# A change to a kernel

A Trainium2 kernel in raw Bass. Each change is traced through the code before it is run; then its result is given, and at the end why.

## The inputs

From the reference program:

~~~python
D_MODEL = 1024
BATCH = 1
SEQ = 512
DEPTH = 2
DEC_BATCH = 8
DEC_SEQ = 8
PAST_LEN = 4096
PAGE_SIZE = 128
N_MIXERS = 2
N_LAYERS_A = (DEPTH + 1) // 2
N_LAYERS_B = DEPTH // 2
PLE_DIM = 256
CONV_W = 4
D_RNN = 1536
N_BLOCKS_A = 6
BLOCK_A = D_RNN // N_BLOCKS_A
LRU_C = 8.0
INNER_M = 2 * D_MODEL
N_HEADS_M = 4
HEAD_DIM_M = INNER_M // N_HEADS_M
QKV_BLOCK = 4
N_QKV_BLOCKS = INNER_M // QKV_BLOCK
CHUNK_M = 64
D_FF = ((8 * D_MODEL + 3 * 256 - 1) // (3 * 256)) * 256
EPS = 1e-6
kernel_name = "hybrid_rglru_mlstm_decoder_step"
~~~

The reference program's inputs, by name, type and shape:

~~~text
x_prompt: float32 [1, 512, 1024]
x_sample: float32 [8, 8, 1024]
state_rglru_conv: float32 [1, 8, 3, 1536]
state_rglru_h: float32 [1, 8, 1536]
state_mlstm_conv: float32 [1, 8, 3, 2048]
state_mlstm_C: float32 [1, 8, 4, 512, 512]
state_mlstm_n: float32 [1, 8, 4, 512]
state_mlstm_m: float32 [1, 8, 4]
p_prompt: float32 [2, 1, 512, 256]
p_sample: float32 [2, 8, 8, 256]
norm_mix: float32 [2, 1024]
norm_ffn: float32 [2, 1024]
norm_final: float32 [1024]
rg_w_in: float32 [1, 1024, 3072]
rg_conv_w: float32 [1, 4, 1536]
rg_conv_b: float32 [1, 1536]
rg_w_r: float32 [1, 6, 256, 256]
rg_b_r: float32 [1, 1536]
rg_w_i: float32 [1, 6, 256, 256]
rg_b_i: float32 [1, 1536]
rg_lambda: float32 [1, 1536]
rg_w_out: float32 [1, 1536, 1024]
ml_w_in: float32 [1, 1024, 4096]
ml_conv_w: float32 [1, 4, 2048]
ml_conv_b: float32 [1, 2048]
ml_w_q: float32 [1, 512, 4, 4]
ml_w_k: float32 [1, 512, 4, 4]
ml_w_v: float32 [1, 512, 4, 4]
ml_w_gates: float32 [1, 6144, 8]
ml_b_gates: float32 [1, 8]
ml_norm: float32 [1, 2048]
ml_w_out: float32 [1, 2048, 1024]
ffn_w_up: float32 [2, 1024, 5632]
ffn_w_down: float32 [2, 2816, 1024]
ple_w_proj: float32 [2, 256, 1024]
ple_w_gate: float32 [2, 1024, 1024]
ple_b_gate: float32 [2, 1024]
~~~

## The kernel

This version passes the check below. Parts that the changes do not touch are left out, as marked.

~~~python
import itertools
from contextlib import ExitStack, contextmanager
import concourse.bass as bass
from concourse import mybir
F32 = mybir.dt.float32
F32R = mybir.dt.float32r
ALU = mybir.AluOpType
ACT = mybir.ActivationFunctionType
ds = bass.ds
P = 128
D_MODEL, SEQ, DEC_B, DEC_S = 1024, 512, 8, 8
N_STOK = DEC_B * DEC_S
GROUP_T = N_STOK // 2
T = SEQ + N_STOK
HALF_T = T // 2
# ... lines 16 to 19 left out
CX, CR, CI, CF = D_MODEL // P, D_RNN // P, INNER // P, D_FF // P
# ... lines 21 to 34 left out
HALVES = 2 * UNITS * HEADS
FORMS = {"11": (0, 0, 0), "12": (0, 1, 0), "22": (0, 1, 1), "s3": (0, 0, 1), "s1": (1, 0, 0), "s2": (1, 1, 0), "s4": (1, 2, 0)}
PRODUCTS = [("11", "x11"), ("12", "x21"), ("s2", "t2"), ("s3", "t3"), ("s1", "t1"), ("s4", "x22"), ("22", "t4")]
T_FORMS = ("t1", "t2", "t3", "t4")
UP_JOBS = [(g, j) for g, (_, gn) in enumerate(GROUPS) for j in range(gn // 2)]
FFN_SLABS = sum(8 * (gn // 2) + 4 * (gn // 2) for _, gn in GROUPS)
# ... lines 41 to 47 stand in the diff
SUM_SLABS = {seven_first(layer, g, j) + k + 1 for layer in range(2) for g, j in SEVEN_JOBS for k in range(4)}
LAYER_SUM_SLABS = 4 * len(SEVEN_JOBS)
SEVEN_STARTS = [(0, 1, 2, 3, 4, 5, 6, 7), (0, 5, 6, 7, 4, 1, 2, 3), (0, 5, 6, 7, 4, 2, 3, 1)]
DOWN_BANKS = [((0, 5, 6, 7), (1, 2, 3, 4)), ((0, 5, 6, 7), (1, 2, 3, 4)), ((0, 1, 2, 3), (4, 5, 6, 7))]
def seven_number(layer, g, j):
# ... lines 53 to 59 stand in the diff
STATES_STORED = [16 * (1 + len(range(slot, HALVES, CSLOTS))) for slot in range(CSLOTS)]
UNIT_BANKS = (4, 5, 6, 7)
VECS_LOADED = 16 * 7
ROWS_LOADED = 16 * 8
STATE_JOBS = 2
RG_N = 6
# ... lines 66 to 79 left out
def head_order(h):
    tail = [("u2", UNIT_BANKS), ("ds", (1,)), ("pv2", (2,)), ("n0", (0,)), ("u3", UNIT_BANKS), ("pv3", (3,)), ("den", (2,)),
            ("u4", UNIT_BANKS), ("cp0", (3,)), ("u5", UNIT_BANKS), ("cp1", (1,)), ("hp", (2,)), ("u6", UNIT_BANKS), ("cn", (3,))] \
        + [("next qs", (2,)), ("next ks", (3,))] * (h + 1 < HEADS) \
        + [("cp2", (1,)), ("n1", (0,)), ("u7", UNIT_BANKS), ("cp3", (1,)), ("nt", (2,))]
    if h == 0:
        return [("v0", (4,)), ("v1", (5,)), ("v2", (6,)), ("v3", (7,)), ("v4", (0,)), ("qt", UNIT_BANKS), ("gates", (2, 3)),
                ("qs", (1,)), ("gate_rows", (2, 3)), ("kt", UNIT_BANKS), ("ks", (0,)), ("vs", (4, 5)), ("sc0", (2,)), ("st", (6, 7)), ("sc13", (3,)),
                ("cols", (0,)), ("sel0", (1,)), ("sel2", (0,)), ("sc2s", (1,)), ("u0", UNIT_BANKS),
                ("r0", (2,)), ("r1", (3,)), ("r2", (1,)), ("r3", (2,)), ("pv0", (3,)), ("u1", UNIT_BANKS), ("pv1", (1,))] \
            + [(name, {"ds": (2,), "pv2": (3,), "pv3": (1,), "den": (3,), "cp0": (1,), "hp": (3,), "cp1": (2,), "cp2": (2,), "cn": (1,),
                       "next qs": (3,), "next ks": (1,)}.get(name, banks)) for name, banks in tail]
# ... lines 92 to 94 left out
PIECES = [(h + {"hn": -1, "next qs": 1, "next ks": 1}.get(name, 0), name.split()[-1], banks)
          for h in range(HEADS) for name, banks in head_order(h)] + [(HEADS - 1, "hn", (4,))]
BANKS = {(h, name): banks for h, name, banks in PIECES}
DONE = {(h, name): i + 1 for i, (h, name, _) in enumerate(PIECES)}
DIAG_USED = [max(DONE[h, name] for name in ("v4", "qt", "qs", "kt", "ks", "vs")) for h in range(HEADS)]
def at(h, name):
    return BANKS[h, name][0]
FREED = {(h, name, b): sum(b in banks for _, _, banks in PIECES[:i + 1])
         for i, (h, name, own) in enumerate(PIECES) for b in own}
PROBS_AT = [0, 512, 896, 1152, 1280]
TOKEN_TILES = [(i * P, min(P, T - i * P)) for i in range(-(-T // P))]
# ... lines 106 to 133 left out
def hybrid_trunk(nc, I, O):
    ctx = ExitStack()
    with ctx:
        def sb_in(stack, name, shape, dt=F32):
            return stack.enter_context(nc.sbuf_tensor(name, shape, dt))
# ... lines 139 to 152 left out
        X = sb("X", [P, CX, T])
# ... lines 154 to 158 left out
        VECS1 = sb("VECS1", [P, P])
# ... lines 160 to 182 left out
        def above(stack, name, kb):
            sb_in(stack, name, [P, kb * 256])
        kb36 = [P, CX, T]
        with ExitStack() as pw:
# ... lines 187 to 189 left out
        with ExitStack() as pc:
            C_HALVES = sb_in(pc, "C_HALVES", [P, CSLOTS, 2, HD])
        with ExitStack() as pr:
            above(pr, "weightsr", 24 + 36 + 36 + 36)
# ... lines 194 to 201 left out
        with ExitStack() as p1:
            above(p1, "weights1", 24)
# ... lines 204 to 206 left out
            GATE = sb_in(p1, "GATE", [P, 2, T])
            GATED = sb_in(p1, "GATED", [P, 2, T])
# ... lines 209 to 212 left out
            ML_ROWS = sb_in(p1, "ML_ROWS", [27, INNER])
            N_ROWS = sb_in(p1, "N_ROWS", [P, 2, P])
        with ExitStack() as p7:
            above(p7, "weights7", 24 + 108 + 9 + 9)
            SUM_RAW = sb_in(p7, "SUM_RAW", [P, 4, 3, P])
            SUM_HI = sb_in(p7, "SUM_HI", [P, 4, 3, P], F32R)
# ... lines 219 to 224 stand in the diff
            Y_HI, Y_LO = sb_in(p0, "Y_HI", [P, CR, T], F32R), sb_in(p0, "Y_LO", [P, CR, T], F32R)
            XB_PAD = sb_in(p0, "XB_PAD", [P, 2, WPAD + 1])
            XC_PADS = [sb_in(p0, f"XC_PAD{i}", [P, 2, WPAD + 1]) for i in range(2)]
            XC_HI, XC_LO = sb_in(p0, "XC_HI", [P, 2, T], F32R), sb_in(p0, "XC_LO", [P, 2, T], F32R)
            GELU_T = sb_in(p0, "GELU_T", [P, 2, T])
# ... lines 230 to 238 left out
        with ExitStack() as pl:
            above(pl, "weightsl", 24 + 36)
# ... lines 241 to 245 left out
        with ExitStack() as pj:
            above(pj, "weightsj", 24 + 36)
            P_PROJ = sb_in(pj, "P_PROJ", [P, CX, T])
        P_HI, P_LO = G_HI[:, CX - 2:CX, :], G_LO[:, CX - 2:CX, :]
        with ExitStack() as pf:
            above(pf, "weightsf", 24 + 70)
            Y_ROWS = sb_in(pf, "Y_ROWS", [P, len(TOKEN_TILES), D_MODEL])
        with ExitStack() as p2:
            above(p2, "weights2", 24)
# ... lines 255 to 257 left out
            with ExitStack() as p2a:
                above(p2a, "inputs2", 36)
# ... lines 260 to 284 left out
        EXP_NEG_M, DEN, SCALE_F = SQUARE_SUM[:, 0, :], SQUARE_SUM[:, 1, :], SQUARES[:, 1, :]
# ... lines 286 to 323 left out
        gate_scaled, up_out = sem("gate_scaled"), sem("up_out")
        y_scaled, t_raw, t_hi, t_ready = sem("y_scaled"), sem("t_raw"), sem("t_hi"), sem("t_ready")
        p_loaded, pt_hi, pt_ready = sem("p_loaded"), sem("pt_hi"), sem("pt_ready")
        stored, y_stored, y_tile = sem("stored"), sem("y_stored"), [sem(f"y_tile{i}") for i in range(len(TOKEN_TILES))]
# ... lines 328 to 351 left out
        def pair4(t):
            return t.rearrange("p m (h n) -> p (m h) n", h=2)
# ... lines 354 to 377 left out
        def _(sp):
# ... lines 379 to 458 left out
            def ffn(layer):
                up, down = I["ffn_w_up"][layer], I["ffn_w_down"][layer]
                for g, (g0, gn) in enumerate(GROUPS):
# ... lines 462 to 469 left out
                    ks = gn // 2
# ... lines 471 to 570 left out
            for dst, src in ((O["rg_conv_s"].rearrange("l b t d -> (l b t) d"), RG_ROWS[0:24, :]),
# ... lines 572 to 578 left out
                sp.dma_start(dst, src).then_inc(stored, 16)
            ffn(1)
            ple(1)
            with nc.allow_non_contiguous_dma(reason="m, 36 numbers"):
                sp.dma_start(O["ml_m_p"].rearrange("l b h -> h (l b)"), M_OUT[:, 0:1]).then_inc(stored, 16)
                sp.dma_start(O["ml_m_s"].rearrange("l b h -> h (l b)"), M_OUT[:, 1:1 + DEC_B]).then_inc(stored, 16)
# ... lines 585 to 588 left out
            sp.wait_ge(stored, 16 * 10)
# ... lines 590 to 595 left out
        def _(pool):
# ... lines 597 to 793 left out
            def key_tokens(h):
                bank = at(h, "ks")
                pool.wait_ge(bank_freed[bank], FREED[h, "ks", bank])
# ... lines 797 to 843 left out
        def _(act):
# ... lines 845 to 853 left out
            def split_hi():
                n = slabs.adv()
                if isinstance(n, int) and n > TOTAL:
                    return
                s = phase[0] % 4
                phase[0] += 1
                if isinstance(n, int) and n in SUM_SLABS:
                    raw_t[s].adv()
                    act.wait_ge(sums_ready, summed.adv() // 2 + 1)
                    act.wait_ge(slab_used, n - 4 + 2 * RING)
                    act.activation(W_HI[:, s], W_RAW[:, s], ACT.Copy)
                    act.activation(SUM_HI[:, s], SUM_RAW[:, s], ACT.Copy).then_inc(hi_ready, 1)
                    return
                act.wait_ge(raw_loaded[s], raw_t[s].adv())
                stand_alone(act)
                act.wait_ge(slab_used, n - 4 + 2 * RING)
                stand_alone(act)
                act.activation(W_HI[:, s], W_RAW[:, s], ACT.Copy).then_inc(hi_ready, 1)
            def split_per(n):
                return {slabs: n, **{t: n // 4 for t in raw_t}}
            def prep(c0, gain, hi, norm=True):
                act.wait_ge(x_ready, xr.adv())
                stand_alone(act)
                for m in range(2):
                    if gain is None:
                        ins = act.activation(hi[:, ds(c0 + m, 1), :], X[:, ds(c0 + m, 1), :], ACT.Copy)
                    else:
                        ins = act.activation(hi[:, ds(c0 + m, 1), :], X[:, ds(c0 + m, 1), :], ACT.Copy,
                                             scale=VECS1[:, ds(gain + c0 + m, 1)])
                ins.then_inc(xn_hi, 1)
                if norm:
# ... lines 885 to 888 left out
                    act.activation(SQUARES[:, :, :], X[:, ds(c0, 2), :], ACT.Square).then_inc(sq_ready, 1)
            def std(s):
                uses[s].adv()
                act.wait_ge(misc_done, misc.adv() + FIRST)
                act.activation(RSTD[:, :].rearrange("p (h n) -> p h n", h=2), ps[:, 4 * s:4 * s + 2, 0:HALF_T], ACT.Sqrt,
                               bias=EPS_COL[:, :], scale=1.0 / D_MODEL).then_inc(psum_freed[s], 1)
# ... lines 895 to 918 left out
            for m in range(4):
                prep(2 * m, G_MIX, A_HI, norm=False)
                split_hi()
            act.activation(RSTD_COLS[:, 0:4], RSTD_COLS[:, 0:4], ACT.Sqrt, bias=EPS_COL[:, :], scale=1.0 / D_MODEL)
            act.activation(RSTD_COLS[0:N_STOK, 4:5], RSTD_COLS[0:N_STOK, 4:5], ACT.Sqrt, bias=EPS_COL[0:N_STOK, :], scale=1.0 / D_MODEL)\
                .then_inc(rms_ready, 1)
            link(act.activation(LAM8[:, 0, :], VECS1[:, C_LAM:C_LAM + CR], ACT.Abs))
            act.activation(LAM8[:, 1, :], LAM8[:, 0, :], ACT.Exp, scale=-1.0).then_inc(lam_e, 1)
# ... lines 927 to 929 left out
            for k in range(4):
                split_hi()
            psum_base = [u.now() for u in uses]
            def xc_split(s):
# ... lines 934 to 937 left out
                act.activation(XC_HI[:, :, 0:SEQ], x[:, :, 0:SEQ], ACT.Copy)
                act.activation(XC_HI[:, :, SEQ:T].rearrange("p m (b t) -> p m b t", b=DEC_B),
                               x[:, :, XB0:XB0 + DEC_B * SEG].rearrange("p m (b t) -> p m b t", b=DEC_B)[:, :, :, 0:DEC_S],
                               ACT.Copy).then_inc(xc_hi, 1)
# ... lines 942 to 944 left out
            def gate_r(b, end, slot):
                act.wait_ge(slab_used, end + 2 * RING)
                for m in range(2):
                    ins = act.activation(R_GATE[:, m].rearrange("p (h n) -> p h n", h=2), psv[:, slot, m, :, 0:HALF_T],
                                         ACT.Sigmoid, bias=VECS1[:, C_BR + 2 * b + m:C_BR + 2 * b + m + 1])
                ins.then_inc(psum_freed[slot], 1)
            def gate_i(b, end, slot):
                act.wait_ge(slab_used, end + 2 * RING)
                act.wait_ge(scan_done, b + FIRST)
                for m in range(2):
                    ins = act.activation(I_GATE[:, m].rearrange("p (h n) -> p h n", h=2), psv[:, slot, m, :, 0:HALF_T],
                                         ACT.Sigmoid, bias=VECS1[:, C_BI + 2 * b + m:C_BI + 2 * b + m + 1])
                ins.then_inc(psum_freed[slot], 1)
            def decays(b, r_slot, r_done):
                act.wait_ge(psum_freed[r_slot], psum_base[r_slot] + r_done)
                for m in range(2):
                    c = 2 * b + m
                    ins = act.activation(TANH_T[:, m, :], R_GATE[:, m, :], ACT.Tanh, scale=LAM8[:, 0, c:c + 1])
                ins.then_inc(s_ready, 1)
            def exps(b):
                for m in range(2):
                    c = 2 * b + m
                    act.activation(A_SQUARE[:, m, :], R_GATE[:, m, :], ACT.Exp, scale=LAM8[:, 2, c:c + 1])
                    act.activation(A_PAD[:, m, 0:SEQ], R_GATE[:, m, 0:SEQ], ACT.Exp, scale=LAM8[:, 1, c:c + 1])
                    ins = act.activation(
                        A_PAD[:, m, SEQ:WSCAN].rearrange("p (b t) -> p b t", b=DEC_B)[:, :, 1:HSEG],
                        R_GATE[:, m, SEQ:T].rearrange("p (b t) -> p b t", b=DEC_B), ACT.Exp, scale=LAM8[:, 1, c:c + 1])
# ... lines 972 to 975 left out
            def y_split(b):
                act.wait_ge(y_ready, b + 1)
                act.activation(Y_HI[:, 2 * b:2 * b + 2, :], Y_F32[:, :, :], ACT.Copy).then_inc(y_hi, 1)
            xc_split(0)
            for k in range(4):
                split_hi()
            for s in range(1, RG_N):
                n = rg_slabs(s)
                split_hi()
                split_hi()
                gelu(s - 1)
                split_hi()
                split_hi()
                gate_r(s - 1, n + 5, 1)
                split_hi()
                gate_i(s - 1, n + 6, 0)
                split_hi()
# ... lines 993 to 995 left out
                split_hi()
                root(s - 1)
                split_hi()
                split_hi()
                split_hi()
# ... lines 1001 to 1006 left out
            split_hi()
            split_hi()
            y_split(RG_N - 2)
            exps(RG_N - 1)
            for k in range(3):
                split_hi()
            gelu(RG_N - 1)
            split_hi()
            root(RG_N - 1)
            split_hi()
            split_hi()
# ... lines 1018 to 1023 left out
            for m in range(4):
                for k in range(OUT_AHEAD[m]):
                    split_hi()
                jobs.adv(6)
                uses[m % 2].adv()
                prep(2 * m, G_FFN, A_HI)
# ... lines 1030 to 1040 stand in the diff
                act.activation(FIRST_PRODUCT[:, :], ps[:, seven_banks(g, j)[0][0], 0:HALF_T], ACT.Copy).then_inc(first_out, 1)
            def ffn(layer, gain, last_out, gh):
# ... lines 1043 to 1055 stand in the diff
                        else:
                            act.wait_ge(psum_freed[0], uses[0].adv())
                            uses[1].adv()
# ... lines 1059 to 1064 stand in the diff
                    ks = gn // 2
                    lastg = g == len(GROUPS) - 1
                    if lastg:
                        act.wait_ge(misc_done, misc.adv() + FIRST)
                        act.activation(P_HI[:, :, 0:SEQ], ps[:, 0:4:2, 0:SEQ], ACT.Copy)
                        act.activation(P_HI[:, :, SEQ:T], ps[:, 1:4:2, 0:N_STOK], ACT.Copy).then_inc(pt_hi, 1)
                        uses[0].adv()
                    for m in range(4):
                        for k in range(ks):
                            split_hi()
                        jobs.adv(ks)
# ... lines 1076 to 1078 left out
            def project(P_PROJ):
                for m in range(4):
                    split_hi()
# ... lines 1082 to 1084 left out
                    act.activation(pair4(P_PROJ[:, 2 * m:2 * m + 2, :]), psum4(s), ACT.Copy).then_inc(psum_freed[s], 1)
            def gate(s, c, bias):
                return act.activation(GATE[:, c].rearrange("p (h n) -> p h n", h=2), psv[:, s, c, :, 0:HALF_T], ACT.Sigmoid,
                                      bias=VECS2[:, ds(bias, 1)])
            def ple(P_PROJ, gain, dst, acc0):
                project(P_PROJ)
                act.wait_ge(acc_clear, acc0)
                with loop(act, 2, {**split_per(8), jobs: 8, uses[0]: 1, uses[1]: 1, xr: 2, sq_t: 2}) as j:
                    for m in range(2):
                        for k in range(3):
                            split_hi()
# ... lines 1096 to 1104 left out
                        split_hi()
                        prep(4 * j + 2 * m, gain, dst)
# ... lines 1107 to 1112 left out
            def last_ple(P_PROJ):
                project(P_PROJ)
                act.wait_ge(x_ready, xr.now())
                for m in range(4):
                    for k in range(4):
                        split_hi()
                    s = (m + 1) % 2
                    if m == 3:
# ... lines 1121 to 1125 left out
                        for i, (t0, n) in enumerate(TOKEN_TILES):
# ... lines 1127 to 1139 left out
                for i, (t0, n) in enumerate(TOKEN_TILES):
# ... lines 1141 to 1143 left out
                act.activation(RSTD_COLS[:, 0:5], ROW_TOTAL, ACT.Sqrt, bias=EPS_COL[:, :], scale=1.0 / D_MODEL).then_inc(last_root, 1)
                act.wait_ge(last_rstd, 1)
                for i, c0 in ((0, 4 * P), (2, 0), (4, 4 * P)):
                    n = TOKEN_TILES[i][1]
                    act.wait_ge(gained, 9 + i)
                    act.activation(Y_ROWS[0:n, i, c0:], Y_ROWS[0:n, i, c0:], ACT.Copy, scale=RSTD_COLS[0:n, i:i + 1]).then_inc(y_tile[i], 1)
            ffn(0, G_FFN, A_HI, G_HI)
            ple(P_PROJ, G_MIX + 8, B_HI, 3)
            def ml_pads(n):
                if n:
                    act.wait_ge(conv_done, RG_N + n + FIRST)
                act.activation(XM_PAD[:, :, XB0:XB0 + DEC_B * SEG].rearrange("p m (b t) -> p m b t", b=DEC_B)[:, :, :, 0:TAIL],
                               ML_CONV_IN[:, 2 * n:2 * n + 2, :].rearrange("p m (b t) -> p m b t", b=DEC_B), ACT.Copy).then_inc(pads_ready, 1)
            def value(h, i):
                n, bank = TOKEN_TILES[i][1], at(h, f"v{i}")
                act.wait_ge(piece_done, DONE[h, f"v{i}"])
                act.activation(V_ROWS[0:n, i, :], ps[0:n, bank, :], ACT.Copy).then_inc(bank_freed[bank], 1)
            ml_pads(0)
            for n in range(8):
                m = n % 2
                if n == 0:
                    for k in range(4):
                        split_hi()
                elif n < 7:
                    split_hi()
                    split_hi()
# ... lines 1170 to 1173 left out
                act.activation(mp, XM_PAD[:, :, TAIL:XB0], ACT.Copy)
                act.activation(ms, samples[:, :, :, TAIL:SEG], ACT.Copy).then_inc(xm_copied, 1)
                act.activation(ML_CONV_OUT[:, 2 * n:2 * n + 2, 0:24].rearrange("p m (b t) -> p m b t", b=DEC_B), samples[:, :, :, DEC_S:SEG], ACT.Copy)
                act.activation(ML_CONV_OUT[:, 2 * n:2 * n + 2, 24:27], XM_PAD[:, :, XB0 - TAIL:XB0], ACT.Copy).then_inc(tails_out, 1)
                if n < 6:
                    split_hi()
                    split_hi()
# ... lines 1181 to 1190 left out
            def query(h, c):
                bank = BANKS[h, "qt"][c]
                act.wait_ge(piece_done, DONE[h, "qt"])
                act.activation(Q_T[:, c, 0:SEQ], ps[:, bank, :], ACT.Copy).then_inc(bank_freed[bank], 1)
            def sample_columns(h, name, t):
                bank = at(h, name)
                act.wait_ge(piece_done, DONE[h, name])
                act.activation(t[:, :, SEQ:T], ps[:, bank, 0:4 * N_STOK].rearrange("p (c t) -> p c t", c=4), ACT.Copy)\
                    .then_inc(bank_freed[bank], 1)
            def value_stack(h):
# ... lines 1201 to 1203 left out
                for g in range(2):
                    ins = act.activation(V_STACK[:, g, :], ps[:, b0 + g, :], ACT.Copy, scale=V_NEG[:, g, h:h + 1])
# ... lines 1206 to 1212 left out
            def exps_(h):
                act.wait_ge(e_ready, h + 1)
                act.activation(PROBS[:, :], PROBS[:, :], ACT.Exp, scale=-1.0)
                act.activation(own_probs[h % 2], own_probs[h % 2], ACT.Exp, scale=-1.0).then_inc(exp_done, 1)
# ... lines 1217 to 1222 left out
            def prompt_values(h, v):
                bank = at(h, f"pv{v}")
                act.wait_ge(piece_done, DONE[h, f"pv{v}"])
                act.activation(XC[:, 4 * h + v, 0:SEQ], ps[:, bank, :], ACT.Copy).then_inc(bank_freed[bank], 1)
            def sample_values(h, g):
                act.wait_ge(piece_done, DONE[h, f"n{g}"])
                act.activation(NUM_ROWS[:, g, :], ps[:, 0, :], ACT.Copy).then_inc(bank_freed[0], 1)
# ... lines 1230 to 1232 left out
            def prompt_state(h, kc):
# ... lines 1234 to 1237 left out
                act.activation(C_PROMPT[:, kc, :], ps[:, bank, :], ACT.Copy).then_inc(bank_freed[bank], 1)
# ... lines 1239 to 1242 left out
            def square_denominators(h):
# ... lines 1244 to 1246 left out
                act.activation(SCALE_F, DEN, ACT.Square, scale=EPS ** 0.5).then_inc(den_squared, 1)
            def prompt_normaliser(h):
                bank = at(h, "cn")
                act.wait_ge(piece_done, DONE[h, "cn"])
                act.activation(N_PROMPT[:, h, :], ps[:, bank, 0:4], ACT.Copy).then_inc(bank_freed[bank], 1)
# ... lines 1252 to 1268 left out
            for hf in range(2):
                act.activation(SUMS[:, hf * HALF_T:hf * HALF_T + HALF_T], ps[:, 2 + hf, 0:HALF_T], ACT.Copy).then_inc(bank_freed[2 + hf], 1)
# ... lines 1271 to 1278 left out
            act.wait_ge(bank_freed[bank], FREED[0, "ks", bank])
# ... lines 1280 to 1344 left out
            for g in range(2):
# ... lines 1346 to 1349 left out
                with loop(act, 2, {**split_per(8), jobs: 8, uses[0]: 1, uses[1]: 1, blk: 2}) as j:
                    for m in range(2):
# ... lines 1352 to 1357 left out
                        act.activation(GATE[:, :, :], GATE[:, :, :], ACT.Sigmoid).then_inc(silu_done, 1)
                        act.wait_ge(y_ready, b)
                        stand_alone(act)
                        act.activation(B_HI[:, ds(4 * j + 2 * m, 2), :], GATED[:, :, :], ACT.Copy).then_inc(y_hi, 1)
# ... lines 1362 to 1378 left out
        def _(dve):
# ... lines 1380 to 1440 left out
            dve.tensor_copy(VECS1[:, :], ps[:, 4, 0:P]).then_inc(psum_freed[1], 1)
# ... lines 1442 to 1478 left out
            def rg_conv(s):
# ... lines 1480 to 1484 left out
                conv(XB_PAD, XC_PADS[s % 2], 2 * s, VECS1, C_RCW, C_RCB, CR)
# ... lines 1486 to 1495 left out
            def rg_gate(s, end):
# ... lines 1497 to 1500 left out
                elif s:
# ... lines 1502 to 1554 left out
            link(dve.tensor_scalar(z, VECS1[:, C_LAM:C_LAM + CR], -1.0, 0.0, ALU.mult, ALU.max))
# ... lines 1556 to 1596 left out
            def add_to_x(n_slabs, s, c0, ready):
                dve.wait_ge(slab_used, jobs.adv(n_slabs) + 2 * RING)
                xx = pair4(X[:, ds(c0, 2), :])
# ... lines 1600 to 1603 left out
                    dve.nop().then_inc(x_ready, 1)
            for m in range(4):
                add_to_x(OUT_SLABS[m], m % 2, 2 * m, True)
                xn_lo(2 * m, G_FFN, A_HI, A_LO)
                add_squares_of_x(2)
            rstd(1)
# ... lines 1610 to 1621 stand in the diff
                n = seven_first(layer, g, j)
                for k in (s, s + 1):
                    dve.wait_ge(raw_loaded[k], 16 * (n // 4 + 1))
                w = W_RAW[:, s:s + 2]
                w11, w21, w12, w22 = w[:, :, 0, 0:P], w[:, :, 0, P:2 * P], w[:, :, 1, 0:P], w[:, :, 1, P:2 * P]
                s1, s2, s4 = (SUM_RAW[:, s:s + 2, i, :] for i in range(3))
# ... lines 1628 to 1635 left out
            def combine(layer, g, j):
                q = seven_number(layer, g, j)
                (_, p2, p6, p7, p5, p3, p4), _ = seven_banks(g, j)
                c = pair4(GATE[:, :, :])
# ... lines 1640 to 1654 left out
                dve.tensor_tensor(pair5(GATE[:, :, :]), pair5(GATE[:, :, :]), RB, ALU.mult).then_inc(gate_scaled, 1)
# ... lines 1656 to 1671 left out
            def ffn(layer, hi, lo):
                for g, (g0, gn) in enumerate(GROUPS):
                    ks = gn // 2
                    for j in range(ks):
                        b = blk.adv()
                        y = ys.adv()
# ... lines 1678 to 1691 stand in the diff
                        dve.wait_ge(y_lo, b - 1 + FIRST)
                        if seven(g, j):
                            q = seven_number(layer, g, j)
                            for m, pair in enumerate(seven_banks(g, j)[1]):
                                bank_pair(GATED[:, m, :], GATE[:, m, :], pair, ALU.mult).then_inc(up_out, 1)
                        else:
# ... lines 1698 to 1704 stand in the diff
                        dve.tensor_tensor(pair5(GATED[:, :, :]), pair5(GATED[:, :, :]), RB, ALU.mult).then_inc(y_ready, 1)
                    last = g == len(GROUPS) - 1
                    if last:
                        dve.wait_ge(misc_done, misc.adv() + FIRST)
                        dve.wait_ge(pt_hi, layer + 1)
                        dve.tensor_tensor(P_LO[:, :, 0:SEQ], ps[:, 0:4:2, 0:SEQ], P_HI[:, :, 0:SEQ].bitcast(F32), ALU.subtract)
# ... lines 1711 to 1714 left out
                    for m in range(4):
                        if last:
                            add_to_x(ks, (m + last) % 2, 2 * m, last)
                            xn_lo(2 * m, None, hi, lo)
                            continue
                        if m == 3:
                            ahead(layer, g + 1, 0, 0)
                        dve.wait_ge(slab_used, jobs.adv(ks) + 2 * RING)
                        banks = DOWN_BANKS[g][m % 2]
                        for c in range(2):
                            ins = bank_pair(X[:, 2 * m + c, :], X[:, 2 * m + c, :], banks[2 * c:2 * c + 2], ALU.add)
# ... lines 1726 to 1729 left out
            def ple(P_PROJ, gain, hi, lo):
# ... lines 1731 to 1734 left out
                with loop(dve, 2, {jobs: 8, uses[0]: 1, uses[1]: 1, hi_t: 2, step: 2, sq_sum: 2}) as j:
                    for m in range(2):
# ... lines 1737 to 1740 left out
                        link(dve.tensor_tensor(GATE[:, :, :], GATE[:, :, :], P_PROJ[:, ds(c0, 2), :], ALU.mult))
                        dve.tensor_tensor(X[:, ds(c0, 2), :], X[:, ds(c0, 2), :], GATE[:, :, :], ALU.add).then_inc(x_ready, 1)
                        xn_lo(c0, gain, hi, lo)
# ... lines 1744 to 1746 left out
            def last_ple(P_PROJ):
# ... lines 1748 to 1751 left out
                for m in range(3):
# ... lines 1753 to 1755 left out
                    link(dve.tensor_tensor(GATE[:, :, :], GATE[:, :, :], P_PROJ[:, 2 * m:2 * m + 2, :], ALU.mult))
                    dve.tensor_tensor(X[:, 2 * m:2 * m + 2, :], X[:, 2 * m:2 * m + 2, :], GATE[:, :, :], ALU.add).then_inc(xf_ready, 1)
# ... lines 1758 to 1768 left out
                link(dve.tensor_tensor(GATE[:, 0, :], GATE[:, 0, :], P_PROJ[:, 6, :], ALU.mult))
                dve.wait_ge(last_gate, 2)
                dve.tensor_tensor(GATE[:, 1, :], GATE[:, 1, :], P_PROJ[:, 7, :], ALU.mult).then_inc(last_gated, 1)
                dve.tensor_tensor(X[:, 6, :], X[:, 6, :], GATE[:, 0, :], ALU.add).then_inc(xf_ready, 1)
# ... lines 1773 to 1807 left out
            def v_stack_lo(h):
                dve.wait_ge(v_stack_hi, h + 1)
                for g, bank in enumerate(BANKS[h, "vs"]):
# ... lines 1811 to 1813 left out
            def k_stack_lo(h):
                dve.wait_ge(kw_hi, h + 1)
                for g, bank in enumerate(BANKS[h, "st"]):
# ... lines 1817 to 1861 left out
            def square_mean(h, name, c0, t0, n):
# ... lines 1863 to 1865 left out
                scale = SCALE_F[:, t0:t0 + n]
                dve.scalar_tensor_tensor(scale, ps[:, bank, c0:c0 + n], 1.0 / HD, scale, ALU.mult, ALU.add).then_inc(bank_freed[bank], 1)
            def normalise(h, t0, n, rooted):
                dve.wait_ge(sd_ready, rooted)
                scale = SCALE_F[:, t0:t0 + n]
# ... lines 1871 to 2029 left out
            for g in range(2):
                if g:
                    states()
                with loop(dve, 2, {jobs: 8, uses[0]: 1, uses[1]: 1, blk: 2, ys: 2}) as j:
                    for m in range(2):
# ... lines 2035 to 2038 left out
                        dve.tensor_tensor(pair5(GATE[:, :, :]), psv[:, m, :, :, 0:HALF_T], RB, ALU.mult).then_inc(psum_freed[m], 1)
# ... lines 2040 to 2060 left out
        def _(pe):
# ... lines 2062 to 2068 left out
            def job(s, pairs, operand, before=None, first=0, last=None, own=False, hi_first=False):
                if first == 0:
                    use(s)
                for i in range(first, pairs if last is None else last):
                    if before:
                        before(i)
                    w = phase[0] % 4
                    if hi_first and i == 0:
                        n = slabs.adv()
                        pe.wait_ge(hi_ready, n + DVE_SLABS + LAYER_SUM_SLABS)
                        for part in range(2):
                            if part:
                                pe.wait_ge(lo_ready, n + RING)
                            for k, m, h in itertools.product(range(2), range(2), range(2)):
                                hi, lo = operand(k)
                                wc, tokens = slice(m * P, m * P + P), slice(h * HALF_T, h * HALF_T + HALF_T)
                                dst = ps[:, 4 * s + 2 * m + h, 0:HALF_T]
                                if part:
                                    ins = pe.matmul(dst, W_LO[:, w, k, wc], hi[:, tokens], start=False, stop=False)
                                else:
                                    pe.matmul(dst, W_HI[:, w, k, wc], hi[:, tokens], start=k == 0, stop=False)
                                    pe.matmul(dst, W_HI[:, w, k, wc], lo[:, tokens], start=False, stop=False)
                        phase[0] += 1
                        ins.then_inc(slab_used, 1)
                        continue
                    if own:
                        pe.wait_ge(lo_dve, dve_slabs.adv())
                    else:
                        pe.wait_ge(lo_ready, slabs.adv() + RING)
                    phase[0] += 1
                    for k in range(2):
                        hi, lo = operand(2 * i + k)
                        for m in range(2):
                            wc = slice(m * P, m * P + P)
                            for q, (a, x) in enumerate(((W_HI, hi), (W_HI, lo), (W_LO, hi))):
                                for h in range(2):
                                    ins = pe.matmul(ps[:, 4 * s + 2 * m + h, 0:HALF_T], a[:, w, k, wc], x[:, h * HALF_T:h * HALF_T + HALF_T],
                                                    start=i == 0 and k == 0 and q == 0,
                                                    stop=i == pairs - 1 and k == 1 and q == 2)
                    ins.then_inc(slab_used, 1)
            def norm(s, acc):
                use(s)
                pe.wait_ge(acc_ready, acc)
# ... lines 2112 to 2115 left out
            def chunks(hi, lo):
                return lambda k: (hi[:, k, :], lo[:, k, :])
            def starts(acc, xn0):
                def before(i):
                    if i == CX // 2 - 1:
                        norm(1, acc)
                    pe.wait_ge(xn_ready, xn0 + i + 1)
                return before
# ... lines 2124 to 2160 left out
            job(0, 4, chunks(A_HI, A_LO), between)
            job(1, 4, chunks(A_HI, A_LO))
            for s in range(1, RG_N):
                job(0, 4, chunks(A_HI, A_LO), own=True)
                pe.wait_ge(xc_ready, s)
                job(1, 1, chunks(XC_HI, XC_LO))
                job(0, 1, chunks(XC_HI, XC_LO))
                job(1, 4, chunks(A_HI, A_LO))
            pe.wait_ge(xc_ready, RG_N)
            job(0, 1, chunks(XC_HI, XC_LO))
            job(1, 1, chunks(XC_HI, XC_LO))
            y_wait = lambda i: pe.wait_ge(y_lo, i + 1 + FIRST)
            job(0, 6, chunks(Y_HI, Y_LO), y_wait, last=5)
            job(1, 6, chunks(Y_HI, Y_LO), y_wait, last=5)
            job(0, 6, chunks(Y_HI, Y_LO), y_wait, first=5)
            job(1, 6, chunks(Y_HI, Y_LO), y_wait, first=5)
            job(0, 6, chunks(Y_HI, Y_LO))
            job(1, 6, chunks(Y_HI, Y_LO))
            y_done = [6]
            def product_operand(name, i, hi, lo):
                if name in T_FORMS:
                    f = T_FORMS.index(name)
                    return t_form(T_HI, i, f), t_form(T_LO, i, f)
                k, h = int(name[1]) - 1, int(name[2]) - 1
                return tuple(t[:, 2 * i + k, h * HALF_T:h * HALF_T + HALF_T] for t in (hi, lo))
# ... lines 2186 to 2192 stand in the diff
                    phase[0] += 1
                    for p, (weight, tokens) in enumerate(PRODUCTS):
                        if i == 0:
                            if p == 0 and q % len(SEVEN_JOBS) == 0:
                                pe.wait_ge(t_ready, 4 * (layer + 1))
                            if p == 0 and first:
                                pe.wait_ge(psum_freed[0], uses[0].now())
                            elif p == 0:
                                pe.wait_ge(combined, 4 * q)
                            elif p == 4 and first:
                                pe.wait_ge(psum_freed[1], uses[1].now())
                            elif p == 4 or p == 5:
                                if not first:
                                    pe.wait_ge(up_out, 2 * q - (p == 4))
                        of_sums, at_k, at_m = FORMS[weight]
                        w_hi, w_lo = ((SUM_HI[:, w, at_k, :], SUM_LO[:, w, at_k, :]) if of_sums else
                                      (W_HI[:, w, at_k, at_m * P:at_m * P + P], W_LO[:, w, at_k, at_m * P:at_m * P + P]))
                        x_hi, x_lo = product_operand(tokens, i, hi, lo)
                        for k, (a, x) in enumerate(((w_hi, x_hi), (w_hi, x_lo), (w_lo, x_hi))):
                            ins = pe.matmul(ps[:, banks[p], 0:HALF_T], a, x, start=i == 0 and k == 0, stop=i == 3 and k == 2)
                        if i == 3 and p in (0, 2, 3, 4):
                            ins.then_inc(product_done, 1)
                    ins.then_inc(slab_used, 1)
            def bank_job(pairs, operand, halves, free, before=None):
                for i in range(pairs):
# ... lines 2218 to 2222 left out
                    for k in range(2):
                        hi, lo = operand(2 * i + k)
                        for m in range(2):
                            if i == 0 and k == 0:
                                free(m)
                            for q, (a, x) in enumerate(((W_HI, hi), (W_HI, lo), (W_LO, hi))):
# ... lines 2229 to 2233 left out
            def up_job(layer, g, j, hi, lo):
# ... lines 2235 to 2240 left out
                bank_job(4, chunks(hi, lo), seven_banks(g, j)[1], free)
            def down_job(layer, g, m, ks, gh, gl):
                q = seven_number(layer, g, ks - 1)
                def free(half):
# ... lines 2245 to 2248 left out
                    elif m == 1:
                        pe.wait_ge(up_out, 2 * q + 2)
# ... lines 2251 to 2253 left out
                banks = DOWN_BANKS[g][m % 2]
                bank_job(ks, chunks(gh, gl), (banks[0:2], banks[2:4]), free, lambda i: pe.wait_ge(y_lo, y_done[0] + i + 1 + FIRST))
            def ffn(layer, hi, lo, gh, gl, acc, xn0):
                for g, (g0, gn) in enumerate(GROUPS):
                    last = g == len(GROUPS) - 1
                    ks = gn // 2
                    for j in range(ks):
                        if seven(g, j):
                            seven_job(layer, g, j, hi, lo)
                            up_job(layer, g, j, hi, lo)
                        else:
                            job(0, 4, chunks(hi, lo), starts(acc, xn0))
                            job(1, 4, chunks(hi, lo))
# ... lines 2267 to 2274 stand in the diff
                        else:
                            down_job(layer, g, m, ks, gh, gl)
                    y_done[0] += ks
            def turn_in(layer):
                pe.wait_ge(p_loaded, 32 * (layer + 1))
                use(0)
                for c in range(2):
                    for i, (t0, n) in enumerate(TOKEN_TILES):
                        dst = ps[:, 2 * c, t0:t0 + n] if t0 < SEQ else ps[:, 2 * c + 1, 0:n]
                        ins = pe.transpose(dst, P_ROWS[0:n, i, c * P:c * P + P], IDENT[0:n, 0:n])
                ins.then_inc(misc_done, 1)
            def project(layer, P_HI, P_LO):
                pe.wait_ge(pt_ready, layer + 1)
                for m in range(4):
                    job((m + 1) % 2, 1, chunks(P_HI, P_LO))
            def ple(P_HI, P_LO, hi, lo, xn0):
                project(0, P_HI, P_LO)
                with loop(pe, 2, {slabs: 8, uses[0]: 1, uses[1]: 1}) as j:
                    for m in range(2):
                        job((m + 1) % 2, 4, chunks(hi, lo), lambda i: pe.wait_ge(xn_ready, xn0 + i + 1))
            def turn_out(i, c, bank, c0):
                t0, n = TOKEN_TILES[i]
                return pe.transpose(ps[0:n, bank, c0:c0 + P], X[:, c, t0:t0 + n], IDENT[:, :])
            def last_ple(P_HI, P_LO, hi, lo, xn0):
                project(1, P_HI, P_LO)
                for m in range(3):
                    job((m + 1) % 2, 4, chunks(hi, lo), lambda i: pe.wait_ge(xn_ready, xn0 + i + 1))
# ... lines 2302 to 2320 left out
                job(0, 4, chunks(hi, lo), between)
                def add_columns(i, src, first):
                    t0, n = TOKEN_TILES[i]
                    pe.matmul(ps[0:n, LAST_BANKS[i], P:2 * P], src[:, t0:t0 + n], IDENT[:, :], start=first, stop=not first, skip_group_check=True)
                pe.wait_ge(tile_sums, 10)
                pe.wait_ge(gained, 8)
                for i in range(5):
                    if i == 4:
                        pe.wait_ge(last_gate, 1)
                    add_columns(i, X[:, 7, :], True)
                pe.wait_ge(last_gated, 1)
                for i in range(5):
                    add_columns(i, GATE[:, 1, :], False)
# ... lines 2334 to 2338 left out
            job(0, 4, chunks(B_HI, B_LO), starts(8, 12))
            job(1, 4, chunks(B_HI, B_LO))
            with loop(pe, 3, {slabs: 8, uses[0]: 1, uses[1]: 1}) as j:
                for s in range(2):
                    job(s, 4, chunks(B_HI, B_LO))
# ... lines 2344 to 2396 left out
            def sample_broadcasts():
                take(0, "sel2")
                for k, t in enumerate((MAX_ROW[:, SEQ:T], EXP_ROW[:, SEQ:T], OLD_W_ROW[:, :])):
                    ins = pe.matmul(ps[:, at(0, "sel2"), k * N_STOK:k * N_STOK + N_STOK], HEAD_SEL[:, :], t, start=True, stop=True)
                done(0, "sel2", ins)
            def sample_key_rows(h):
                take(h, "st")
                pe.wait_ge(k_stack_in, h + 1)
                for g, bank in enumerate(BANKS[h, "st"]):
# ... lines 2406 to 2626 left out
            for g in range(2):
                if g:
                    states()
                if g == 0:
                    for b in range(4):
                        pe.wait_ge(bank_freed[b], max(n for (_, _, at), n in FREED.items() if at == b))
                    job(0, 4, chunks(A_HI, A_LO), lambda i: pe.wait_ge(xn_ready, 16 + i + 1), hi_first=True)
# ... lines 2634 to 2642 left out
                with loop(pe, 2, {slabs: 8, uses[0]: 1, uses[1]: 1}) as j:
                    for s in range(2):
                        job(s, 4, chunks(B_HI, B_LO), lambda i: pe.wait_ge(y_lo, y0 + 4 * g + i + 1 + FIRST))
# ... lines 2646 to 2659 left out
    arrays, ins, outs = {}, {}, {}
# ... lines 2661 to 2663 left out
        ins[name] = nc.dram_tensor(f"in_{name}_dram", a.shape, _mybir.dt.from_np(a.dtype), kind="ExternalInput").ap()
# ... lines 2665 to 2669 left out
~~~

## The check

Each version is built for the chip and then run in the instruction-level simulator with its race detector on. The run must end, and the outputs must be finite and agree with the reference within bounds. A version can fail by a data race, a semaphore race, a deadlock, NaN or inf, wrong values, a read of memory that it has not written, or a refusal by the build. The simulator fills memory that was never written with NaN and refuses most reads of bytes that still belong to an earlier tile. The race detector takes semaphore waits and drains, with what follows from them, as order. Queue order serves between TensorE's matmuls and transposes, except in the row-tile case below; on another engine it does not order a compute instruction's write after an earlier compute instruction's read, whatever the distance. It also counts as data races, when nothing orders them, two engines on one PSUM bank and 32-partition quadrant, reads included; two matmuls from different row tiles of one tiling mode into one bank and quadrant; and two Pool instructions in which different Q7 cores both read or both write the same 16 partitions, the cores being counted from each operand's start partition. A wait on an engine's compute instruction covers its earlier compute instructions. Most reads of SBUF or PSUM bytes last written under another tensor's name are refused, padding included.

## Change 1, to the kernel above

~~~diff
--- before.py
+++ after.py
@@ -41,7 +41,7 @@
 FFN_FIRST = (84, 84 + FFN_SLABS + 20 + 96)
 GROUP_FIRST = [sum(12 * (gn // 2) for _, gn in GROUPS[:g]) for g in range(len(GROUPS))]
 def seven(g, j):
-    return (g, j) != (0, 0)
+    return g > 0 or j > 1
 SEVEN_JOBS = [gj for gj in UP_JOBS if seven(*gj)]
 def seven_first(layer, g, j):
     return FFN_FIRST[layer] + GROUP_FIRST[g] + 8 * j
@@ -53,7 +53,7 @@
     return layer * len(SEVEN_JOBS) + SEVEN_JOBS.index((g, j))
 def seven_banks(g, j):
     a, b, c, d, e, f, k, x = SEVEN_STARTS[g]
-    for _ in range(j - (g == 0)):
+    for _ in range(j - (2 if g == 0 else 0)):
         a, b, c, d, e, f, k, x = d, f, k, e, x, b, c, a
     return (a, b, c, d, e, f, k), (tuple(sorted((x, a))), (b, c))
 HI_SLOTS, LO_SLOTS, RAW_SLOTS = (0, 1), (2, 3), (4, 5)
@@ -219,6 +219,10 @@
             SUM_LO = sb_in(p7, "SUM_LO", [P, 4, 3, P], F32R)
             above(p7, "norms7", 1)
             FIRST_PRODUCT = sb_in(p7, "FIRST_PRODUCT", [P, HALF_T])
+        with ExitStack() as pt:
+            above(pt, "weightst", 24 + 108 + 9 + 9)
+            TOKEN_SUMS = [sb_in(pt, f"TOKEN_SUMS{i}", [P, 2, T]) for i in range(2)]
+            TOKEN_ROWS = sb_in(pt, "TOKEN_ROWS", [P, 2, T])
         T_HI, T_LO = B_HI, B_LO
         with ExitStack() as p0:
             above(p0, "weights0", 24 + 36)
@@ -1030,11 +1034,11 @@
             std(1)
             def scaled_pair(i, gain):
                 for m in range(2):
-                    ins = act.activation(GATED[:, m, :], X[:, 2 * i + m, :], ACT.Copy, scale=VECS1[:, gain + 2 * i + m:gain + 2 * i + m + 1])
+                    ins = act.activation(TOKEN_ROWS[:, m, :], X[:, 2 * i + m, :], ACT.Copy, scale=VECS1[:, gain + 2 * i + m:gain + 2 * i + m + 1])
                 ins.then_inc(y_scaled, 1)
             def sums_hi(layer, i):
                 act.wait_ge(t_raw, 4 * layer + i + 1)
-                act.activation(T_HI[:, 2 * i:2 * i + 2, :], GATE[:, :, :], ACT.Copy).then_inc(t_hi, 1)
+                act.activation(T_HI[:, 2 * i:2 * i + 2, :], TOKEN_SUMS[i % 2][:, :, :], ACT.Copy).then_inc(t_hi, 1)
             def first_product(layer, g, j):
                 q = seven_number(layer, g, j)
                 act.wait_ge(product_done, 4 * q + 1)
@@ -1043,13 +1047,25 @@
                 for g, (g0, gn) in enumerate(GROUPS):
                     for j in range(gn // 2):
                         for k in range(4):
-                            if not seven(g, j):
-                                scaled_pair(k, gain)
-                            elif k == 3:
-                                first_product(layer, g, j)
+                            if seven(g, j):
+                                if k == 3:
+                                    first_product(layer, g, j)
+                                split_hi()
+                                continue
+                            if (j, k) == (1, 0):
+                                scaled_pair(2, gain)
                             split_hi()
-                            if not seven(g, j):
-                                sums_hi(layer, k)
+                            if (j, k) == (0, 0):
+                                if layer:
+                                    act.wait_ge(stored, 16 * 8)
+                                scaled_pair(0, gain)
+                            elif (j, k) == (0, 1):
+                                sums_hi(layer, 0)
+                            elif (j, k) == (1, 0):
+                                sums_hi(layer, 2)
+                                scaled_pair(3, gain)
+                            elif (j, k) == (1, 1):
+                                sums_hi(layer, 3)
                         b = blk.adv()
                         if seven(g, j):
                             act.wait_ge(gate_scaled, seven_number(layer, g, j) + 1)
@@ -1059,6 +1075,10 @@
                         act.activation(GATE[:, :, :], GATE[:, :, :], ACT.Silu).then_inc(silu_done, 1)
                         for k in range(4):
                             split_hi()
+                            if (g, j, k) == (0, 0, 0):
+                                scaled_pair(1, gain)
+                            elif (g, j, k) == (0, 0, 1):
+                                sums_hi(layer, 1)
                         jobs.adv(8)
                         act.wait_ge(y_ready, b)
                         act.activation(gh[:, 2 * j:2 * j + 2, :], GATED[:, :, :], ACT.Copy).then_inc(y_hi, 1)
@@ -1610,12 +1630,13 @@
             dve.wait_ge(std_ready, stds.adv())
             def token_sums(layer, i):
                 dve.wait_ge(y_scaled, 4 * layer + i + 1)
-                x, t = pair4(GATED[:, :, :]), pair4(GATE[:, :, :])
+                raw = TOKEN_SUMS[i % 2][:, :, :]
+                x, t = pair4(TOKEN_ROWS[:, :, :]), pair4(raw)
                 link(dve.tensor_tensor(t[:, 0:4:2], x[:, 1:4:2], x[:, 0:2], ALU.subtract))
                 link(dve.tensor_tensor(t[:, 1], x[:, 3], t[:, 0], ALU.subtract))
                 dve.tensor_tensor(t[:, 3], x[:, 2], t[:, 1], ALU.subtract).then_inc(t_raw, 1)
                 dve.wait_ge(t_hi, 4 * layer + i + 1)
-                dve.tensor_tensor(T_LO[:, 2 * i:2 * i + 2, :], GATE[:, :, :], T_HI[:, 2 * i:2 * i + 2, :].bitcast(F32),
+                dve.tensor_tensor(T_LO[:, 2 * i:2 * i + 2, :], raw, T_HI[:, 2 * i:2 * i + 2, :].bitcast(F32),
                                   ALU.subtract).then_inc(t_ready, 1)
                 dve.wait_ge(t_ready, 4 * layer + i + 1)
             def weight_sums(layer, g, j, s):
@@ -1678,14 +1699,14 @@
                         if seven(g, j):
                             combine(layer, g, j)
                         else:
-                            for i in range(4):
+                            for i in ((2, 3) if j else (0,)):
                                 token_sums(layer, i)
                             dve.wait_ge(slab_used, jobs.adv(4) + 2 * RING)
                             dve.tensor_tensor(pair5(GATE[:, :, :]), psv[:, 0, :, :, 0:HALF_T], RB, ALU.mult).then_inc(psum_freed[0], 1)
                             uses[0].adv()
-                            if layer:
-                                dve.wait_ge(stored, 16 * 8)
-                        if j + 1 < ks:
+                            if not j:
+                                token_sums(layer, 1)
+                        if j + 1 < ks and seven(g, j + 1):
                             ahead(layer, g, j + 1, 0)
                         dve.wait_ge(slab_used, jobs.adv(4) + 2 * RING)
                         dve.wait_ge(silu_done, y)
@@ -1698,7 +1719,7 @@
                             link(dve.tensor_tensor(pair5(GATED[:, :, :]), psv[:, 1, :, :, 0:HALF_T], pair5(GATE[:, :, :]), ALU.mult))
                             dve.nop().then_inc(psum_freed[1], 1)
                             uses[1].adv()
-                        if j + 1 < ks:
+                        if j + 1 < ks and seven(g, j + 1):
                             ahead(layer, g, j + 1, 1)
                         if seven(g, j):
                             dve.wait_ge(up_out, 2 * q + 2)
@@ -2186,7 +2207,7 @@
             def seven_job(layer, g, j, hi, lo):
                 q = seven_number(layer, g, j)
                 banks = seven_banks(g, j)[0]
-                first = j == (g == 0)
+                first = j == (2 if g == 0 else 0)
                 for i in range(4):
                     pe.wait_ge(lo_dve, dve_slabs.adv())
                     w = phase[0] % 4
@@ -2267,8 +2288,8 @@
                     if last:
                         q = seven_number(layer, g, ks - 1)
                         pe.wait_ge(combined, 4 * q + 4)
+                        turn_in(layer)
                         pe.wait_ge(up_out, 2 * q + 2)
-                        turn_in(layer)
                     for m in range(4):
                         if last:
                             job((m + last) % 2, ks, chunks(gh, gl), lambda i: pe.wait_ge(y_lo, y_done[0] + i + 1 + FIRST))
~~~

### Trace

1. Hunks in order.
   - `seven`: job (0,1) becomes an ordinary job. `SEVEN_JOBS`, `SUM_SLABS` and `LAYER_SUM_SLABS` follow.
   - `seven_banks`: for g == 0 the rotation count is j-2, not j-1.
   - New stack `pt`: `TOKEN_SUMS0/1` and `TOKEN_ROWS`, [P, 2, T] fp32.
   - ACT: `scaled_pair` writes `TOKEN_ROWS`; `sums_hi` reads `TOKEN_SUMS[i % 2]`.
   - ACT `ffn`: the four token pairs are spread over jobs 0 and 1, with `stored` waited on ACT in layer 1.
   - ACT, second half of job 0: pair 1.
   - DVE `token_sums`: new buffers, with calls 0 and 1 in job 0 and 2 and 3 in job 1. The `stored` wait is removed, and `ahead` runs only before a seven job.
   - PE `first`: j == 2 in group 0.
   - PE: `turn_in` goes before the `up_out` wait.

2. Group sizes. CF = 2816/128 = 22, so there are 11 jobs. `G_HI` has CX = 8 chunks, and `P_HI` takes its last two while the last group is live, so that group has at most 6 chunks. With three entries in `DOWN_BANKS`, the groups hold 8, 8 and 6 chunks, giving ks = 4, 4, 3. Seven jobs per layer: 2 + 4 + 3 = 9, formerly 10.

3. Slab counts. A seven job advances `dve_slabs` four times for its first half, while an ordinary job advances `slabs`. `LAYER_SUM_SLABS` falls from 40 to 36 and PE's `n` rises by 4, so `hi_first`'s sum `n + DVE_SLABS + LAYER_SUM_SLABS` is unchanged in total. `seven_first` still counts 8 slabs per job. The counts agree.

4. New memory. T = 576, so each tile is 2*576*4 = 4608 bytes. From 150 KiB: sums0 150-154.5, sums1 154.5-159, rows 159-163.5. `SUM_RAW`, `SUM_HI` and `SUM_LO` take 150-168 KiB, so `pt` lies over them and ends below `p7`. No space is added.
   Could `ahead(0, 2, 0)` overwrite `TOKEN_SUMS0` too early? In job 1 DVE first runs `token_sums` 2 and 3, each ending in waits on `t_hi` and `t_ready`. The ACT read and the DVE read are both complete. ACT's `SUM_HI` write waits for `sums_ready`, which is later still. Closed.

5. Names and initialisation. `scaled_pair` writes both m rows of `TOKEN_ROWS`. `token_sums` writes quarters 0 and 2, then 1, then 3, so all of the tile is written before `sums_hi` reads it after `t_raw`. All of these are fp32 SBUF operands, legal on ACT and DVE.

6. Token handshake, layer 0.
   - ACT: split, pair 0 (`y_scaled` 1), split, wait `t_raw` 1, `t_hi` 1, two splits, wait `psum_freed[0]`.
   - DVE: `token_sums(0)`, `GATE` multiply, `psum_freed[0]`, then waits for `y_scaled` 2.
   - ACT: Silu, split, pair 1, split, wait `t_raw` 2.
   - Job 1: pair 2 before the first split, then `sums_hi(2)` and pair 3, then `sums_hi(3)`.
   Each rewrite of `TOKEN_ROWS` follows a `t_raw` wait that covers DVE's reads. PE asks for `t_ready` 4 only in the first seven job, which is now j = 2. No cycle appears.

7. The removed DVE `stored` wait. In layer 1 ACT waits `stored >= 128` before pair 0, and DVE waits for `y_scaled` 5 before touching the token buffers or the later `SUM_RAW`. The order carries over. The tensors that earlier held 159-163.5 KiB are partly in omitted lines, so their last readers stay undecided.

8. Banks of the seven jobs in group 0. The start is (0,1,2,3,4,5,6,7).
   - j = 2: products in 0,1,2,3,4,5,6; up pairs (0,7) and (1,2). `first` is true, so p = 0 waits `psum_freed[0]` (banks 0-3) and p = 4 waits `psum_freed[1]`. Sound.
   - j = 3, one rotation to (d,f,k,e,x,b,c,a) = (3,5,6,4,7,1,2,0): products in 3,5,6,4,7,1,2; up pairs (0,3) and (5,6).
   Formerly j = 3 had two rotations, (4,1,2,7,0,5,6,3), with up pairs (3,4) and (1,2).

9. Does the parity matter to the down jobs? `DOWN_BANKS[0]` is unchanged: ((0,5,6,7), (1,2,3,4)). Formerly m = 0 took 0,5,6,7, disjoint from up banks 1,2,3,4, and m = 1 took exactly the up banks after `elif m == 1: pe.wait_ge(up_out, 2 * q + 2)`. Group 1, after three rotations of (0,5,6,7,4,1,2,3), gives (3,1,2,0,7,5,6,4) with up pairs (3,4) and (1,2), the same pattern. In group 0, m = 0 now writes banks 0, 5 and 6, which hold the up results of job j = 3.

10. Is there another wait that holds m = 0 back? Its branch of `free` is omitted. The `up_out` wait printed for m = 1 would be redundant if m = 0 already had it, so m = 0's branch most plausibly waits only for the products (`combined`). Another wait is `before`, `y_lo >= y_done[0] + i + 1 + FIRST`. At i = 0 this asks for block 0 of the group, finished long before; only i = 3 asks for block 3, the one that depends on the up results. The sets for i = 0, 1 and 2 are not held by it.

11. The other party. In job j = 3 DVE ends `combine`, scales `GATE`, waits for `silu_done`, then reads pairs (0,3) and (5,6) through `bank_pair(GATED..., GATE..., pair, ALU.mult).then_inc(up_out, 1)`. PE, after its last up matmul, goes to down m = 0 with `combined` already met. Unless another wait holds it back, its first matmul into bank 0 overwrites what DVE has yet to read, or meets the read in the same bank and quadrant. The Trainium skill's PSUM page says two engines on one bank and quadrant at once collide, with no arbitration. TensorE's queue order says nothing about DVE's read.

12. `turn_in` before `up_out`. Group 2, j = 2: two rotations of (0,5,6,7,4,2,3,1) give (4,5,6,1,0,2,3,7), with up pairs (4,7) and (5,6). `turn_in` writes banks 0-3, whose products are covered by `combined >= 4q + 4`. No overlap with the up banks; this move is sound.

13. Weighing. The token pipeline, the overlay with `p7` and the moved `turn_in` hold as far as the lines show. The rotation parity of group 0 likely does not: its final up banks 0, 5 and 6 are taken by down job m = 0 without a visible wait on `up_out`. The forecast is a data race on PSUM in layer 0's first group, ahead of any wrong values it would cause. A remaining doubt is the omitted m = 0 branch of `free`.

Verdict before the run: it fails with a data race (chance of passing: 14 in 100).

### Result

The version deadlocked.

~~~text
DeadlockException: Deadlock detected!
simulate(): machine quiescent with 25 timeline(s) still parked — deadlock:
  core 0 I-11149: parked on SemWait { wait: SyncWait { sync_type: semaphore, id: 109, ant_name: Some("psum1_freed"), wait_mode: sem_ge_imm, wait_value: Some(22), wait_reg: None }, receive_overhead_ns: 12 }
  core 0 I-1931: parked on SemWait { wait: SyncWait { sync_type: semaphore, id: 148, ant_name: Some("y_hi"), wait_mode: sem_ge_imm, wait_value: Some(8), wait_reg: None }, receive_overhead_ns: 35 }
  core 0 I-283: parked on SemWait { wait: SyncWait { sync_type: semaphore, id: 106, ant_name: Some("lo_dve"), wait_mode: sem_ge_imm, wait_value: Some(21), wait_reg: None }, receive_overhead_ns: 0 }
[cut]
~~~

## Trying a fix

The printed waits are `psum1_freed` >= 22, `y_hi` >= 8 and `lo_dve` >= 21. By its large number I-11149 is likely PE's. With job (0,1) ordinary, PE runs `job(0, 4, chunks(hi, lo), starts(acc, xn0))` twice per layer. At i == 3 `starts` calls `norm(1, acc)`, which takes slot 1 by `use(1)`. ACT's `std(1)`, which frees it, runs once. At j = 1 the next `job(1, ...)` therefore waits for a release that nobody makes. DVE then never ends job 1: `y_hi` stays at 7 (six blocks plus job 0), and the first seven slab stays behind `lo_dve` 20. The new `seven` set this off; `starts` must serve only j = 0. Besides, step 11's bank reuse remains: `down_job` m = 0 of group 0 gets a wait for `up_out`.

~~~diff
--- before.py
+++ after.py
@@ -2263,4 +2263,6 @@
             def down_job(layer, g, m, ks, gh, gl):
                 q = seven_number(layer, g, ks - 1)
+                if g == 0 and m == 0:
+                    pe.wait_ge(up_out, 2 * q + 2)
                 def free(half):
                     if half:
@@ -2284,5 +2286,5 @@
                             up_job(layer, g, j, hi, lo)
                         else:
-                            job(0, 4, chunks(hi, lo), starts(acc, xn0))
+                            job(0, 4, chunks(hi, lo), None if j else starts(acc, xn0))
                             job(1, 4, chunks(hi, lo))
                     if last:
~~~

Slot 1 is taken once per release again, and job 1's tokens are already ready from job 0. The added `up_out` wait puts every bank read of seven job j = 3 before the first down matmul, whatever the left-out branch of `free` waits for. DVE reaches that `up_out` without any down result, so no cycle should arise. What stays open is left-out SP or Pool code that assumes one ordinary job, and earlier tensors under `TOKEN_ROWS`. Chance of passing: 77 in 100.

The patched version passed the check.

The run bears out the repeated `norm`, and the patch cures that fault; the patched version was not run on a chip. The `up_out` wait was not run alone, so its need is not proven: that `free` lacks it at m = 0 was a guess at left-out lines. Keeping `j - (g == 0)` in `seven_banks`, with `psum_freed[1]` waited for at p == 0, would be another place, which was not run. "runs once" holds for the printed `std(1)` before layer 0; layer 1's is left out.

## Why change 1 failed

Each use of a slot needs one release before the next use of that slot can start. The body of `use` is left out, but the wait on `psum1_freed` in the message and the passing patch agree with this. Before the change (0,0) was the one ordinary job of a layer, so `norm` and its release came in equal numbers. A chip would hang too: the Trainium skill's page on debugging hangs lists unsatisfiable semaphore waits as a cause.

The trace in hindsight. No step visited the PE call `job(0, 4, chunks(hi, lo), starts(acc, xn0))`, an unchanged line that the new `seven` makes run a second time. Step 6 closed with "No cycle appears" after following `y_scaled`, `t_raw`, `t_hi`, `t_ready` and `psum_freed[0]`, and never `psum_freed[1]`. Reading `starts` and `norm` would have shown four uses of slot 1 over the two ordinary jobs, against one `std(1)` and two DVE releases.

The bank arithmetic of steps 8 and 9 recounts correctly: up pairs (0,3) and (5,6) against down banks 0, 5, 6, 7. The race drawn in steps 10 and 11 rested on a guess at a branch of `free`. The first run stopped before it could show, and the patched version has a wait in that place, so no run settles it. Step 13 and the verdict therefore named the wrong failure for this run.

To carry over. When a predicate sends one more loop trip down an existing branch, list every callback in that branch on every engine, and count its slot uses and semaphore waits against the releases on the other engines.
